# A change to a kernel

A Trainium2 kernel in Tile. Each change is traced through the code before it is run; then its result is given, and at the end why.

## The inputs

From the reference program:

~~~python
D_MODEL = 1024
BATCH = 1
SEQ = 1024
DEPTH = 2
CHUNK = 64
N_AB = (DEPTH + 1) // 2
N_C = DEPTH // 2
RMS_EPS = 1e-6
RG_WIDTH = D_MODEL
RG_BLOCKS = 16
RG_BLOCK = RG_WIDTH // RG_BLOCKS
RG_CONV = 4
RG_C = 8.0
HG_HEADS = 8
HG_DK = D_MODEL // HG_HEADS
HG_DV = D_MODEL // HG_HEADS
HG_KW = HG_HEADS * HG_DK
HG_VW = HG_HEADS * HG_DV
AB_SPLITS = (RG_WIDTH, RG_WIDTH, HG_KW, HG_KW, HG_VW, HG_VW)
AB_IN = sum(AB_SPLITS)
AB_OUT = RG_WIDTH + HG_VW
RW_HEAD = 64
RW_HEADS = D_MODEL // RW_HEAD
RW_WIDTH = RW_HEADS * RW_HEAD
RW_DECAY_LORA = 64
RW_AAA_LORA = 64
RW_GN_EPS = 64e-5
kernel_name = "hybrid_rglru_hgrn2_rwkv7_trunk"
_first_inputs = setup_inputs
_narrow_inputs = setup_inputs
~~~

The reference program's inputs, by name, type and shape:

~~~text
x: float32 [1, 1024, 1024]
pre_norm: float32 [2, 1024]
post_norm: float32 [2, 1024]
ab_w_in: float32 [1, 1024, 6144]
ab_w_out: float32 [1, 2048, 1024]
rg_conv_w: float32 [1, 4, 1024]
rg_conv_b: float32 [1, 1024]
rg_w_a: float32 [1, 16, 64, 64]
rg_b_a: float32 [1, 1024]
rg_w_x: float32 [1, 16, 64, 64]
rg_b_x: float32 [1, 1024]
rg_lambda: float32 [1, 1024]
hg_lower_bounds: float32 [3, 1024]
hg_out_norm: float32 [1, 128]
rw_mu: float32 [1, 6, 1024]
rw_w_in: float32 [1, 4, 1024, 1024]
rw_w_out: float32 [1, 1024, 1024]
rw_w0: float32 [1, 1024]
rw_w1: float32 [1, 1024, 64]
rw_w2: float32 [1, 64, 1024]
rw_a0: float32 [1, 1024]
rw_a1: float32 [1, 1024, 64]
rw_a2: float32 [1, 64, 1024]
rw_k_k: float32 [1, 1024]
rw_k_a: float32 [1, 1024]
rw_r_k: float32 [1, 16, 64]
rw_ln_w: float32 [1, 1024]
rw_ln_b: float32 [1, 1024]
~~~

## The kernel

This version passes the check below. Parts that the changes do not touch are left out, as marked.

~~~python
from contextlib import ExitStack
import concourse.bass as bass
import concourse.tile as tile
from concourse import mybir
from concourse.masks import make_identity
F32 = mybir.dt.float32
F32R = mybir.dt.float32r
U8 = mybir.dt.uint8
AF = mybir.ActivationFunctionType
ALU = mybir.AluOpType
AX = mybir.AxisListType
PSUM = bass.MemoryType.PSUM
DRAM = bass.MemoryType.DRAM
P = 128
S = 1024
D = 1024
KT = D // P
HALF = 512
# ... lines 19 to 21 left out
VECS = ["pre0", "pre1", "cw0", "cw1", "cw2", "cw3", "cb", "ba", "bx", "lam", "lb0", "lb1", "lb2",
        "mu0", "mu1", "mu2", "mu3", "mu4", "mu5", "w0", "a0", "kk", "ka", "rk"]
VIDX = {n: i * KT for i, n in enumerate(VECS)}
NV = len(VECS) * KT
class Net:
    def __init__(self, tc, ctx, a, out):
        self.tc, self.nc, self.ctx, self.a, self.out = tc, tc.nc, ctx, a, out
        self.const = ctx.enter_context(tc.tile_pool(name="const", bufs=1))
        self.dram = ctx.enter_context(tc.tile_pool(name="dram", bufs=1, space=DRAM))
# ... lines 31 to 36 stand in the diff
    def run(self, until=9):
        self.layer0()
        if until == 0:
            self.psx.close()
            return
        self.u1ctx = ExitStack()
        self.u1pool = self.u1ctx.enter_context(self.pool("u1", KT, side="right"))
        self.earlyx = ExitStack()
        self.early = self.earlyx.enter_context(self.pool("early", KT, side="right"))
        self.layer1_consts()
        with ExitStack() as cx:
            self.out0(cx)
        if until == 1:
            self.u1ctx.close()
# ... lines 51 to 61 stand in the diff
        nc, c = self.nc, self.const
        self.ident = c.tile([P, P], F32, name="ident")
        make_identity(nc, self.ident)
        self.vec = c.tile([P, NV], F32, name="vec")
        nc.sync.dma_start(out=self.vec, in_=self.a["vec"])
        self.mhalf = c.tile([P, 64], F32, name="mhalf")
# ... lines 68 to 73 left out
    def mask_from(self, pool, tmp, name, shape, conds):
# ... lines 75 to 83 left out
        for pat, base, cm in conds:
            nc.gpsimd.affine_select(out=view, in_=view, pattern=pat, compare_op=ALU.is_ge, fill=0.0,
                                    base=base, channel_multiplier=cm)
# ... lines 87 to 89 left out
    def weights(self, cx, name, units, bufs):
        self.wp = cx.enter_context(self.pool(name, bufs))
        self.order, self.ahead = list(units), None
    def load_unit(self):
        nc, i = self.nc, self.order.pop(0)
        parts = []
        for h in range(2):
            w = self.wp.tile([P, 1024], F32, name="w", bufs=2)
            nc.gpsimd.dma_start(out=w, in_=self.a["W"][i, :, h * 1024:(h + 1) * 1024])
            hi = self.wp.tile([P, 1024], F32R, name="wh")
            nc.scalar.copy(hi, w)
            lo = self.wp.tile([P, 1024], F32R, name="wl")
            nc.gpsimd.tensor_sub(lo, w, hi.bitcast(F32))
            parts.append((hi, lo))
        return parts
    def unit(self):
        w = self.ahead or self.load_unit()
        self.ahead = self.load_unit() if self.order else None
        return w
    def split(self, x, hi, lo, eng=None):
        self.nc.scalar.copy(hi, x)
        (eng or self.nc.vector).tensor_sub(lo, x, hi.bitcast(F32))
    def dense_t2(self, w, e, uh, ul, th):
        nc = self.nc
        ps = self.psd.tile([P, HALF], F32, name="mm")
        for k in range(KT):
            wh, wl = w[k // 4]
            c = k % 4 * 256 + e * P
            a, b = uh[th][k], ul[th][k]
            nc.tensor.matmul(ps, lhsT=wh[:, c:c + P], rhs=a, start=(k == 0), stop=False)
            nc.tensor.matmul(ps, lhsT=wh[:, c:c + P], rhs=b, start=False, stop=False)
            nc.tensor.matmul(ps, lhsT=wl[:, c:c + P], rhs=a, start=False, stop=(k == KT - 1))
            if k % 4 == 3:
                yield
        return ps
    def dense_t(self, *args):
        g = self.dense_t2(*args)
        try:
            while True:
                next(g)
        except StopIteration as e:
# ... lines 131 to 137 stand in the diff
            c = slice(k % 4 * 256, (k % 4 + 1) * 256)
            h, l = w[k // 4][0][:, c], w[k // 4][1][:, c]
            nc.tensor.matmul(ps, lhsT=a, rhs=h, start=(k == 0), stop=False)
            nc.tensor.matmul(ps, lhsT=a, rhs=l, start=False, stop=False)
            nc.tensor.matmul(ps, lhsT=b, rhs=h, start=False, stop=(k == KT - 1))
        return ps
# ... lines 144 to 159 left out
    def norm_rows(self, pool, x, sq):
# ... lines 161 to 163 left out
        return self.rstd(pool, ss, 1, 1.0 / D, EPS)
    def layer0(self):
        tc, nc, a = self.tc, self.nc, self.a
        with ExitStack() as cx:
            self.weights(cx, "wp0", [b + j for j in range(4) for b in (16, 20, 8, 12)]
                         + [b + j for j in range(4) for b in (0, 4)], 6)
            up = cx.enter_context(self.pool("u0", 2))
            u3 = lambda n: [up.tile([P, KT, HALF], F32R, name=n) for _ in range(2)]
            uh3, ul3 = u3("uh"), u3("ul")
            uh, ul = ([[t[:, k, :] for k in range(KT)] for t in u] for u in (uh3, ul3))
            with ExitStack() as c2:
                xp = c2.enter_context(self.pool("xp", 3))
                gain = xp.tile([P, D], F32, name="gain", bufs=1)
                for tt in range(8):
                    x = xp.tile([P, D], F32, name="x")
                    nc.sync.dma_start(out=x, in_=a["x"][tt * P:(tt + 1) * P, :])
                    if tt == 0:
                        nc.sync.dma_start(out=gain, in_=a["rows"][2:3, :].broadcast_to([P, D]))
                    sq = xp.tile([P, D], F32, name="sq", bufs=2)
                    r = self.norm_rows(xp, x, sq)
                    nc.vector.scalar_tensor_tensor(x, x, r, gain, ALU.mult, ALU.mult)
                    th, sl = tt // 4, slice(tt % 4 * P, (tt % 4 + 1) * P)
                    for kh in range(2):
                        ps = self.pss.tile([P, 4, P], F32, name="sm")
# ... lines 188 to 190 left out
                        ks = slice(kh * 4, kh * 4 + 4)
                        self.split(ps, uh3[th][:, ks, sl], ul3[th][:, ks, sl])
            with ExitStack() as c2:
                self.hgrn(c2, uh, ul)
            with ExitStack() as c2:
                self.rglru(c2, uh, ul)
    def hgrn(self, cx, uh, ul):
        tc, nc, a = self.tc, self.nc, self.a
        c = cx.enter_context(self.pool("hgc", 1))
        big = cx.enter_context(self.pool("hgbig", 3))
        hp = cx.enter_context(self.pool("hg", 2))
        stp = cx.enter_context(self.pool("hgst", 4))
# ... lines 203 to 219 left out
        for b in (1, 2, 4, 8, 16):
# ... lines 221 to 224 left out
            nc.vector.tensor_copy(lev[b].rearrange("p (c n) -> p c n", c=4),
                                  m.rearrange("p (o n) -> p o n", o=1).broadcast_to([P, 4, 64]))
        trees = []
        def dense():
            for j in range(4):
                VG = []
                for name in ("V", "G"):
                    w = self.unit()
                    VG.append([big.tile([P, 4, 256], F32, name=name) for _ in range(2)])
                    for tt in range(8):
                        ps = self.dense_n(w, uh, ul, tt)
                        o = VG[-1][tt // 4][:, tt % 4, :]
                        if name == "V":
                            nc.vector.tensor_copy(o, ps)
                        else:
                            sg = hp.tile([P, 256], F32, name="sg")
                            nc.scalar.activation(sg, ps, AF.Sigmoid)
                            nc.vector.tensor_mul(o, ps, sg)
                        yield
                wq = self.unit()
                wf = self.unit()
                st = [None, None]
                for th in range(2):
                    tr = []
                    for hd in range(2):
                        hh = 2 * j + hd
                        pq = yield from self.dense_t2(wq, hd, uh, ul, th)
                        sg = hp.tile([P, HALF], F32, name="sgq")
                        nc.scalar.activation(sg, pq, AF.Sigmoid)
                        Q = hp.tile([P, HALF], F32, name="Q", bufs=4)
                        nc.vector.tensor_mul(Q, pq, sg)
                        pf = yield from self.dense_t2(wf, hd, uh, ul, th)
                        F = hp.tile([P, HALF], F32, name="F", bufs=4)
                        nc.scalar.activation(F, pf, AF.Sigmoid)
# ... lines 259 to 265 left out
        for _ in dense():
# ... lines 267 to 271 left out
    def advance(gens):
        try:
            next(gens[0])
        except StopIteration:
            gens.pop(0)
    def hgrn_half(self, hp, stp, th, tr, st, diag, lev):
        nc = self.nc
        ST, tot = [], []
        for Q, F, K, V, G, row in tr:
            S_ = hp.tile([P, 4, P], F32, name="ST", bufs=4)
            nc.gpsimd.memset(S_, 0.0)
            ps = self.pss.tile([P, 4, P], F32, name="sm")
# ... lines 284 to 295 left out
                ps = self.pss.tile([P, 4, 64], F32, name="sm")
# ... lines 297 to 329 left out
        for i, (Q, F, K, V, G, row) in enumerate(tr):
            ps = self.pss.tile([P, 4, P], F32, name="sm")
# ... lines 332 to 335 left out
            pz = self.pss.tile([P, 4, P], F32, name="sm")
            for c in range(4):
                nc.tensor.matmul(pz[:, c, :], lhsT=KN[:, c, :], rhs=V[:, c, :], start=True, stop=True)
            po = self.pss.tile([P, 4, P], F32, name="sm")
# ... lines 340 to 361 left out
            ps = self.pss.tile([P, 4, P], F32, name="sm")
# ... lines 363 to 419 left out
                        ps = self.pss.tile([P, HALF], F32, name="sm")
# ... lines 421 to 453 left out
    def out0(self, cx):
# ... lines 455 to 461 left out
        mp = cx.enter_context(self.pool("mg", 16))
        rp = cx.enter_context(self.pool("rows", 1))
        self.mt = rp
        post = rp.tile([P, D], F32, name="post", bufs=1)
        nc.sync.dma_start(out=post, in_=a["rows"][0:1, :].broadcast_to([P, D]))
        for th in range(2):
# ... lines 468 to 476 left out
            Y = [rp.tile([P, D], F32, name="Y", bufs=4) for _ in range(4)]
            for dh in range(2):
                ps = [self.psd.tile([P, HALF], F32, name="mm") for _ in range(4)]
# ... lines 480 to 491 left out
                for t4 in range(4):
                    nc.scalar.copy(Y[t4][:, dh * HALF:(dh + 1) * HALF], ps[t4])
            for t4 in range(4):
                tt = th * 4 + t4
                y = Y[t4]
                x = rp.tile([P, D], F32, name="xr")
                nc.sync.dma_start(out=x, in_=a["x"][tt * P:(tt + 1) * P, :])
                sq = rp.tile([P, D], F32, name="sq1")
                r = self.norm_rows(rp, y, sq)
                nc.vector.scalar_tensor_tensor(y, y, r, post, ALU.mult, ALU.mult)
                nc.vector.tensor_add(y, y, x)
                nc.sync.dma_start(out=self.x1d[tt * P:(tt + 1) * P, :], in_=y)
                r = self.norm_rows(rp, y, sq)
                nc.vector.tensor_scalar(y, y, r, None, ALU.mult)
            for k in range(KT):
                ps = self.pss.tile([P, HALF], F32, name="sm")
                for t4 in range(4):
                    nc.tensor.transpose(ps[:, t4 * P:(t4 + 1) * P], Y[t4][:, k * P:(k + 1) * P], self.ident)
                o = 1 + th * HALF
                nc.scalar.mul(self.ut[k][:, o:o + HALF], ps, self.v("pre1", k))
            if th == 0:
                self.rmix = self.mixes(self.early, 0, 0)
# ... lines 514 to 519 left out
    def mixes(self, mp, p, th, eng=None):
        hi = [mp.tile([P, HALF], F32R, name=f"xh{th}") for _ in range(KT)]
        lo = [mp.tile([P, HALF], F32R, name=f"xl{th}") for _ in range(KT)]
        for k in range(KT):
            m = self.mt.tile([P, HALF], F32, name="mix", bufs=2)
            self.mix(p, k, th, m)
            self.split(m, hi[k], lo[k], eng)
        return hi, lo
    def layer1_consts(self):
        nc, c = self.nc, self.const
        self.egc = c.tile([P, 16, KT], F32, name="egc")
        self.bon = c.tile([P, 8, 2, KT], F32, name="bon")
# ... lines 532 to 540 left out
    def layer1_proj(self):
        tc, nc, a = self.tc, self.nc, self.a
        dt = lambda n, s: self.dram.tile(s, F32, name=n)
# ... lines 544 to 547 left out
        self.a12d = dt("a12d", [16, 2, 32, KT, 32])
        self.xb = dt("xb", [8, 64, 16, 48])
        self.ytd = dt("ytd", [16, P, HALF])
        self.vd = dt("vd", [S, D])
        self.vbd = dt("vbd", [S, D])
        self.gd = dt("gd", [S, D])
        both = lambda x, y: ((x[0], y[0]), (x[1], y[1]))
        with ExitStack() as cx:
            self.weights(cx, "wp2", range(32, 48), 4)
            mp = cx.enter_context(self.pool("mx", KT))
            with ExitStack() as c2:
                lp = c2.enter_context(self.pool("lora", 1))
                l2 = lp.tile([P, D], F32, name="l2")
                nc.sync.dma_start(out=l2, in_=a["lora2"])
                LT = lp.tile([P, S], F32, name="LT")
                with ExitStack() as c3:
                    self.mt = c3.enter_context(self.pool("mt", 2))
                    l1 = self.mt.tile([P, KT, P], F32, name="l1", bufs=1)
                    nc.sync.dma_start(out=l1, in_=a["lora1"])
                    hi, lo = both(self.rmix, self.mixes(mp, 0, 1))
                    def receptance(w, j, th):
                        for e2 in range(2):
                            ps = self.dense_t(w, e2, hi, lo, th)
                            o = self.mt.tile([P, HALF], F32, name="r")
                            nc.scalar.copy(o, ps)
                            nc.sync.dma_start(out=self.rd[2 * j + e2, :, th * HALF:(th + 1) * HALF], in_=o)
                    w = [self.unit(), self.unit()]
# ... lines 575 to 577 left out
                    k0 = self.mixes(mp, 1, 0)
                    for th in range(2):
                        sl = slice(th * HALF, (th + 1) * HALF)
                        ps = [self.pss.tile([P, HALF], F32, name="sm") for _ in range(2)]
                        for k in range(KT):
                            for i in range(2):
                                r = slice(i * 64, (i + 1) * 64)
                                m = self.mt.tile([P, HALF], F32, name="mix")
# ... lines 586 to 589 left out
                        nc.scalar.copy(LT[64:128, sl], ps[1][64:128, :])
                    for j in (2, 3):
                        w = self.unit()
                        for th in range(2):
                            receptance(w, j, th)
                    hi, lo = both(k0, self.mixes(mp, 1, 1))
                self.psx.close()
                self.earlyx.close()
                with ExitStack() as c3:
                    kp = c3.enter_context(self.pool("kp", 2))
                    self.sel = kp.tile([P, 2], F32, name="sel", bufs=1)
# ... lines 601 to 603 left out
                    rks = kp.tile([P, KT, 2], F32, name="rks", bufs=1)
                    nc.vector.memset(rks, 0.0)
                    rk = self.vec[:, VIDX["rk"]:VIDX["rk"] + KT]
                    nc.vector.tensor_copy(rks[0:64, :, 0], rk[0:64, :])
                    nc.vector.tensor_copy(rks[64:128, :, 1], rk[64:128, :])
                    cst = kp.tile([P, 8, 64], F32, name="cst", bufs=1)
                    nc.gpsimd.memset(cst, 1.0)
                    nc.gpsimd.memset(cst[:, :, 0:1], 0.0)
                    self.rks, self.cst, self.LT, self.l2 = rks, cst, LT, l2
# ... lines 613 to 618 stand in the diff
                            for e2 in range(2):
                                e = 2 * j + e2
                                pk = self.dense_t(w, e2, hi, lo, th)
# ... lines 622 to 679 stand in the diff
        sl = slice(th * HALF, (th + 1) * HALF)
        cs = slice(th * 8, (th + 1) * 8)
        es = slice(e * P, (e + 1) * P)
        t = lambda n, **kw: kp.tile([P, HALF], F32, name=n, **kw)
        c3 = lambda x: x.rearrange("p (c t) -> p c t", t=64)
        pw = self.pss.tile([P, HALF], F32, name="l")
        nc.tensor.matmul(pw, lhsT=l2[0:64, es], rhs=LT[0:64, sl], start=True, stop=True)
        pa = self.pss.tile([P, HALF], F32, name="l")
# ... lines 688 to 694 left out
        pn = self.pss.tile([P, 4, 2], F32, name="n")
# ... lines 696 to 703 left out
        rn = kp.tile([P, 4, 2], F32, name="rn")
        nc.vector.tensor_scalar(rn, pn, 1e-24, None, ALU.max)
        nc.vector.reciprocal(rn, rn)
        E1 = kp.tile([P, 8, 65], F32, name="E1")
# ... lines 708 to 711 left out
        yield
        pr = self.pss.tile([P, HALF], F32, name="n")
        for q in range(4):
            for h in range(2):
                nc.tensor.matmul(pr[64 * h:64 * h + 64, q * P:(q + 1) * P],
                                 lhsT=rn[:, q, h:h + 1].broadcast_to([P, 64]), rhs=self.ident, start=True, stop=True)
# ... lines 718 to 720 left out
        AR = kp.tile([P, 8, P], F32, name="AR", bufs=3)
# ... lines 722 to 724 left out
        nc.gpsimd.tensor_copy(self.egc[:, cs, e], E1[:, :, 64])
# ... lines 726 to 729 left out
        yield
        pb = self.pss.tile([P, 4, 2], F32, name="s")
        for q in range(4):
            nc.tensor.matmul(pb[:, q, :], lhsT=RK[:, q * P:(q + 1) * P], rhs=rks[:, e, :], start=True, stop=True)
        ps = self.pss.tile([P, 8, 64], F32, name="s")
        for c in range(8):
            for h in range(2):
                hs = slice(64 * h, 64 * h + 64)
                nc.tensor.matmul(ps[hs, c, :], lhsT=c3(BT)[hs, c, :], rhs=AR[hs, c, 0:64], start=True, stop=True)
        nc.vector.tensor_copy(self.bon[:, th * 4:(th + 1) * 4, :, e], pb)
        AB = kp.tile([P, 8, 64], F32, name="AB")
        nc.scalar.copy(AB, ps)
        nc.sync.dma_start(out=self.ard[cs, :, e, :].rearrange("c p t -> p c t"), in_=AR)
        for x, o in ((BT, (0, 64)), (KTt, (64, 0))):
            for h in range(2):
                hs = slice(64 * h, 64 * h + 64)
                nc.sync.dma_start(out=self.bkd[cs, hs, e, o[h]:o[h] + 64].rearrange("c p t -> p c t"), in_=c3(x)[hs])
        for h in range(2):
            for i in range(2):
                o = 64 * h + 32 * i
                nc.sync.dma_start(out=self.abd[cs, i * 16 + h * 8 + e].rearrange("c s t -> s c t"),
                                  in_=AB[o:o + 32, :, 32 * i:32 * i + 32])
            nc.sync.dma_start(out=self.a12d[cs, h, :, e, :].rearrange("c s t -> s c t"),
# ... lines 753 to 759 stand in the diff
        nc.gpsimd.memset(self.YI, 0.0)
        for d in range(2):
            for r in range(8):
# ... lines 763 to 774 stand in the diff
            return bass.AP(t.tensor, t.offset + off, [list(t.ap[0])] + dims)
        yield
        def solve(yo, nk, ao):
            for i in range(1, 16):
                n = i + 1
                kd = [[16, nk]] if nk > 1 else []
                k0 = [[0, nk]] if nk > 1 else []
                pr = fv(PR, 0, ([[8 * n, nk]] if nk > 1 else []) + [[n, 8], [1, n]])
                nc.vector.tensor_mul(pr, fv(YP, yo, kd + [[48, 8], [1, n]]),
                                     fv(BL, ao + i, k0 + [[0, 8], [32, n]]))
                yield
                nc.vector.tensor_reduce(fv(YP, yo + i, kd + [[48, 8]]), pr, AX.X, ALU.add)
                yield
        yield from solve(0, 1, 0)
        for q in range(4):
            pr = fv(PR, 0, [[256, 2], [16, 16], [1, 16]])
            nc.vector.tensor_mul(pr, fv(YP, q * 96, [[48, 2], [0, 16], [1, 16]]),
                                 fv(BL, 16, [[0, 2], [1, 16], [32, 16]]))
            yield
            nc.vector.tensor_reduce(YP[:, 2 * q:2 * q + 2, 16:32], pr, AX.X, ALU.add)
            yield
# ... lines 796 to 898 stand in the diff
                for h in range(2):
                    hs = slice(64 * h, 64 * h + 64)
                    nc.tensor.matmul(ps[h][:, q, :], lhsT=BK[hs, eg * 4 + q, :], rhs=GM[hs, h, eg * 4 + q, :],
                                     start=True, stop=True)
            for h in range(2):
                es = slice(eg * 4, eg * 4 + 4)
# ... lines 905 to 923 stand in the diff
        pv = lambda ps: ps.rearrange("p (e v) -> p e v", v=64)
# ... lines 925 to 962 stand in the diff
            hs = slice(64 * h, 64 * h + 64)
            src = (slice(ch * 64, (ch + 1) * 64), slice(h * HALF, (h + 1) * HALF))
            nc.sync.dma_start(out=V[hs], in_=self.vbd[src])
            nc.sync.dma_start(out=G[hs], in_=self.gd[src])
        nc.gpsimd.tensor_add(V, V, self.lnb)
        nc.gpsimd.tensor_mul(V, V, G)
        nc.gpsimd.tensor_mul(G, G, self.lnw)
        m = gp.tile([P, KT], F32, name="m8")
# ... lines 971 to 973 left out
        sq = gp.tile([P, HALF], F32, name="sq2", bufs=1)
        nc.scalar.activation(sq, y, AF.Square)
        va = gp.tile([P, KT], F32, name="va")
        nc.vector.tensor_reduce(va, g3(sq), AX.X, ALU.add)
        r = self.rstd2(gp, va, KT, 1.0 / 64, GN_EPS)
# ... lines 979 to 1020 stand in the diff
    w_in = f["ab_w_in"][0].reshape(KT, P, 24, 256).transpose(2, 1, 0, 3).reshape(24, P, 2048)
    w_out0 = f["ab_w_out"][0].reshape(4, 4, P, 2, 512).transpose(0, 3, 2, 1, 4).reshape(8, P, 2048)
    rw = f["rw_w_in"][0]
    vg = rw[2:].reshape(2, D, KT, 2, 64).transpose(0, 1, 3, 2, 4).reshape(2, D, D)
    rw = np.concatenate([rw[:2], vg], axis=0)
    rw = rw.reshape(4, KT, P, 4, 256).transpose(0, 3, 2, 1, 4).reshape(16, P, 2048)
    w_out1 = f["rw_w_out"][0].reshape(4, 2, 2, 64, D).transpose(0, 2, 1, 3, 4).reshape(D, D)
    w_out1 = w_out1.reshape(2, 4, P, 2, 512).transpose(0, 3, 2, 1, 4).reshape(4, P, 2048)
    W = np.concatenate([w_in, w_out0, rw, w_out1], axis=0)
    src = {"pre0": f["pre_norm"][0], "pre1": f["pre_norm"][1], "cb": f["rg_conv_b"][0], "ba": f["rg_b_a"][0],
# ... lines 1031 to 1041 left out
    rows = np.concatenate([f["post_norm"], f["pre_norm"][:1]])
    ln = np.stack([f["rw_ln_w"][0], f["rw_ln_b"][0]]).reshape(2, KT, 2, 64).transpose(0, 2, 1, 3).reshape(2, 2, HALF)
    arrays = {"x": f["x"][0], "W": W, "vec": vec, "gnorm": f["hg_out_norm"][0].reshape(P, 1),
              "rg_w_a": f["rg_w_a"][0], "rg_w_x": f["rg_w_x"][0], "lora1": lora1, "lora2": lora2, "rows": rows, "ln": ln}
    return {k: np.ascontiguousarray(v) for k, v in arrays.items()}
def kernel(**inputs):
    import concourse.bacc as bacc
    from concourse.bass_utils import run_bass_kernel_spmd
# ... lines 1050 to 1055 left out
    out = nc.dram_tensor("out_0", (S, D), F32, kind="ExternalOutput").ap()
    with tile.TileContext(nc) as tc:
        with ExitStack() as ctx:
            Net(tc, ctx, aps, out).run()
    r = run_bass_kernel_spmd(nc, [arrays], core_ids=[0])
    return r.results[0]["out_0"].reshape(1, S, D)
~~~

## The check

Each version is built for the chip and then run in the instruction-level simulator with its race detector on. The run must end, and the outputs must be finite and agree with the reference within bounds. A version can fail by a data race, a semaphore race, a deadlock, NaN or inf, wrong values, a read of memory that it has not written, or a refusal by the build. The simulator fills memory that was never written with NaN and refuses most reads of bytes that still belong to an earlier tile. Tile gives a tile its slot at its first write; tiles of one tag take their slots in the order in which the code first writes them, while other ready work may be reordered; a deadlock over slots is found when the kernel is built.

## Change 1, to the kernel above

~~~diff
--- before.py
+++ after.py
@@ -31,6 +31,7 @@
         self.psx = ExitStack()
         self.psd = self.psx.enter_context(self.pool("psd", 4, space=PSUM))
         self.pss = self.psx.enter_context(self.pool("pss", 4, space=PSUM))
+        self.dps = lambda: self.psd.tile([P, HALF], F32, name="mm")
         self.consts()
         self.mgd = self.dram.tile([2 * KT, P, S], F32, name="mgd")
         self.x1d = self.dram.tile([S, D], F32, name="x1d")
@@ -51,11 +52,6 @@
             self.psx.close()
             return
         self.layer1_proj()
-        self.psx.close()
-        if until == 2:
-            return
-        self.psb = self.ctx.enter_context(self.pool("psb", 1, space=PSUM))
-        self.layer1_chain()
     def pool(self, name, bufs, **kw):
         return self.tc.tile_pool(name=name, bufs=bufs, reuse_waits="tile", **kw)
     def consts(self):
@@ -131,7 +127,7 @@
             return e.value
     def dense_n(self, w, uh, ul, tt):
         nc = self.nc
-        ps = self.psd.tile([P, HALF], F32, name="mm")[:, 0:256]
+        ps = self.dps()[:, 0:256]
         sl = slice(tt % 4 * P, (tt % 4 + 1) * P)
         for k in range(KT):
             a, b = uh[tt // 4][k][:, sl], ul[tt // 4][k][:, sl]
@@ -613,6 +609,7 @@
                     self.psd = c3.enter_context(self.pool("psd2", 2, space=PSUM))
                     self.pss = c3.enter_context(self.pool("pss2", 2, space=PSUM))
                     run = []
+                    advance = lambda: [g for g in run if next(g, True) is None]
                     for j in range(4):
                         w = self.unit()
                         for th in range(2):
@@ -622,58 +619,135 @@
                                 R = kp.tile([P, HALF], F32, name="R", bufs=3)
                                 nc.sync.dma_start(out=R, in_=self.rd[e, :, th * HALF:(th + 1) * HALF])
                                 run.append(self.prep(kp, e, th, pk, R))
-                                run = [g for g in run if next(g, True) is None]
-                    while run:
-                        run = [g for g in run if next(g, True) is None]
-            self.psx = ExitStack()
-            self.psd = self.psx.enter_context(self.pool("psd3", 4, space=PSUM))
-            self.pss = self.psx.enter_context(self.pool("pss3", 4, space=PSUM))
-            self.mt = cx.enter_context(self.pool("mt2", 3))
-            self.iv = cx.enter_context(self.pool("iv", 2))
-            self.invert_consts()
-            nxt = [self.mixes(mp, 2, th, nc.gpsimd) for th in range(2)]
-            for p in (2, 3):
-                hi, lo = both(*nxt)
-                for j in range(4):
-                    w = self.unit()
-                    cs = slice(j * 256, (j + 1) * 256)
-                    for tt in range(8):
-                        ps = self.dense_n(w, hi, lo, tt)
-                        rs = slice(tt * P, (tt + 1) * P)
-                        o = self.mt.tile([P, 256], F32, name="vg")
-                        if p == 2:
-                            nc.scalar.copy(o, ps)
-                            nc.sync.dma_start(out=self.vd[rs, cs], in_=o)
-                            vb = self.mt.tile([P, 256], F32, name="vb", bufs=2)
-                            g4 = lambda x: x.rearrange("p (g v) -> p g v", v=64)
-                            b = self.bon[:, tt, j // 2, (j % 2) * 4:(j % 2) * 4 + 4]
-                            nc.gpsimd.tensor_mul(g4(vb), g4(o),
-                                                 b.rearrange("p (g o) -> p g o", o=1).broadcast_to([P, 4, 64]))
-                            nc.sync.dma_start(out=self.vbd[rs, cs], in_=vb)
-                        else:
-                            nc.scalar.activation(o, ps, AF.Sigmoid)
-                            nc.vector.tensor_mul(o, ps, o)
-                            nc.sync.dma_start(out=self.gd[rs, cs], in_=o)
-                    if p == 2 and j == 3:
-                        nxt = [self.mixes(mp, 3, th, nc.gpsimd) for th in range(2)]
-                        self.u1ctx.close()
-                        self.wo = self.ctx.enter_context(self.pool("wo", 4, side="right"))
-                        self.W = []
-                    if p == 3 and j > 1:
-                        self.output_weights(46 + j)
-                    if j % 2 == 0:
-                        i = (p - 2) * 4 + j
-                        for _ in zip(self.invert(i), self.invert(i + 1)):
-                            pass
-    def output_weights(self, i):
-        nc = self.nc
-        for h in range(2):
-            w = self.wp.tile([P, 1024], F32, name="w", bufs=2)
-            nc.gpsimd.dma_start(out=w, in_=self.a["W"][i, :, h * 1024:(h + 1) * 1024])
-            hi = self.wo.tile([P, 1024], F32R, name="woh")
-            lo = self.wo.tile([P, 1024], F32R, name="wol")
-            self.split(w, hi, lo, nc.gpsimd)
-            self.W.append((hi, lo))
+                                run = advance()
+                    self.mt = kp
+                    v0 = self.mixes(mp, 2, 0)
+                    run = advance()
+                    run = advance()
+                    v1 = self.mixes(mp, 2, 1)
+                    run = advance()
+                    hi, lo = both(v0, v1)
+            self.chain_phase(cx, mp, hi, lo)
+    def vpiece(self, w, hi, lo, j, tt):
+        nc = self.nc
+        ps = self.dense_n(w, hi, lo, tt)
+        rs, cs = slice(tt * P, (tt + 1) * P), slice(j * 256, (j + 1) * 256)
+        o = self.mt.tile([P, 256], F32, name="vg", bufs=3)
+        nc.scalar.copy(o, ps)
+        nc.sync.dma_start(out=self.vd[rs, cs], in_=o)
+        vb = self.mt.tile([P, 256], F32, name="vb", bufs=2)
+        g4 = lambda x: x.rearrange("p (g v) -> p g v", v=64)
+        b = self.bon[:, tt, j // 2, (j % 2) * 4:(j % 2) * 4 + 4]
+        nc.gpsimd.tensor_mul(g4(vb), g4(o), b.rearrange("p (g o) -> p g o", o=1).broadcast_to([P, 4, 64]))
+        nc.sync.dma_start(out=self.vbd[rs, cs], in_=vb)
+    def gpiece(self, w, hi, lo, j, tt):
+        nc = self.nc
+        ps = self.dense_n(w, hi, lo, tt)
+        rs, cs = slice(tt * P, (tt + 1) * P), slice(j * 256, (j + 1) * 256)
+        o = self.mt.tile([P, 256], F32, name="vg", bufs=3)
+        nc.scalar.activation(o, ps, AF.Sigmoid)
+        nc.vector.tensor_mul(o, ps, o)
+        nc.sync.dma_start(out=self.gd[rs, cs], in_=o)
+    def chain_phase(self, cx, mp, hi, lo):
+        nc, a = self.nc, self.a
+        both = lambda x, y: ((x[0], y[0]), (x[1], y[1]))
+        self.mp = mp
+        self.psb = cx.enter_context(self.pool("psb", 1, space=PSUM))
+        self.nd = 0
+        def dps():
+            self.nd += 1
+            return self.bank("pd" if self.nd % 2 else "pe")
+        self.dps = dps
+        self.big = big = cx.enter_context(self.pool("cb", 1))
+        self.cc = [cx.enter_context(self.pool("cc0", 1))]
+        self.mt = cx.enter_context(self.pool("mt2", 2))
+        ivx = ExitStack()
+        self.iv = ivx.enter_context(self.pool("iv", 2))
+        self.invert_consts()
+        self.merges = []
+        self.solves = [self.solve_pairs(i) for i in (0, 2, 4, 6)]
+        self.SV, self.YTc, self.G, self.Y, self.yd = {}, {}, {}, {}, self.dram.tile([16, P, HALF], F32, name="yd")
+        for j in range(4):
+            w = self.unit()
+            for tt in range(8):
+                self.vpiece(w, hi, lo, j, tt)
+                self.background(4)
+                if j == 3 and tt == 4:
+                    g0 = self.mixes(mp, 3, 0, nc.gpsimd)
+        g1 = self.mixes(mp, 3, 1, nc.gpsimd)
+        self.u1ctx.close()
+        self.cc.append(cx.enter_context(self.pool("cc1", 1, side="right")))
+        hi, lo = both(g0, g1)
+        self.chain_consts()
+        self.values(0)
+        nc.gpsimd.memset(self.SV[0][0:64, 0], 0.0)
+        nc.gpsimd.memset(self.SV[0][64:128, 1], 0.0)
+        for _ in self.gram(0):
+            pass
+        self.dps = lambda: self.bank("po")
+        def gates():
+            for j in range(4):
+                w = self.unit()
+                for tt in range(8):
+                    self.gpiece(w, hi, lo, j, tt)
+                    yield
+        def output():
+            for tt in range(8):
+                yield from self.project(tt)
+        self.fill = gates()
+        for ch in range(16):
+            if ch == 9:
+                while self.solves or self.merges:
+                    self.background(8)
+                ivx.close()
+                self.gp = cx.enter_context(self.pool("gp", 2))
+                self.output_consts()
+                self.output_weights()
+                for c in range(2):
+                    self.norm(c)
+                    self.turn(c)
+                self.fill = output()
+            if ch + 1 < 16:
+                self.values(ch + 1)
+                gr = self.gram(ch + 1)
+            else:
+                gr = iter(())
+            for stage in self.chain(ch):
+                self.background(4)
+                next(gr, None)
+                if ch > 0:
+                    next(self.fill, None)
+            for _ in gr:
+                pass
+        self.norm(15)
+        self.turn(15)
+        for _ in self.fill:
+            pass
+    def background(self, n):
+        for _ in range(n):
+            if not self.solves:
+                break
+            if next(self.solves[0], True) is not None:
+                self.solves.pop(0)
+        if self.merges and next(self.merges[0], True) is not None:
+            self.merges.pop(0)
+    def solve_pairs(self, i):
+        for _ in zip(self.invert(i), self.invert(i + 1)):
+            yield
+        self.merges += [self.merge(ch) for ch in range(2 * i, 2 * i + 4)]
+    def output_weights(self):
+        nc = self.nc
+        self.W = {}
+        for dh in range(2):
+            for kg in range(2):
+                for h in range(2):
+                    w = self.wp.tile([P, 1024], F32, name="w", bufs=2)
+                    nc.gpsimd.dma_start(out=w, in_=self.a["W"][48 + kg * 2 + dh, :, h * 1024:(h + 1) * 1024])
+                    for q in range(2):
+                        hi = self.mp.tile([P, HALF], F32R, name=f"xh{dh}")
+                        lo = self.mp.tile([P, HALF], F32R, name=f"xl{dh}")
+                        self.split(w[:, q * HALF:(q + 1) * HALF], hi, lo, nc.gpsimd)
+                        self.W[kg * 4 + h * 2 + q, dh] = hi, lo
     def prep(self, kp, e, th, pk, R):
         nc = self.nc
         LT, l2, rks, cst = self.LT, self.l2, self.rks, self.cst
@@ -753,7 +827,7 @@
                               in_=AB[64 * h:64 * h + 32, :, 32:64])
     def invert_consts(self):
         nc, iv = self.nc, self.iv
-        self.YT = [iv.tile([P, KT, 64], F32, name=f"YT{i}", bufs=1) for i in range(4)]
+        self.YT = [iv.tile([P, KT, 64], F32, name=f"YT{i}", bufs=1) for i in range(2)]
         for t in self.YT:
             nc.gpsimd.memset(t, 0.0)
         self.YI = iv.tile([P, 8, 48], F32, name="YI", bufs=1)
@@ -763,12 +837,12 @@
                 nc.gpsimd.memset(self.YI[64 * d:64 * d + 64, r, 8 * d + r:48:32], 1.0)
     def invert(self, cp):
         nc, iv = self.nc, self.iv
-        BL = iv.tile([P, 1024], F32, name="BL", bufs=4)
+        BL = iv.tile([P, 1024], F32, name="BL")
         for d in range(2):
             nc.sync.dma_start(out=BL[64 * d:64 * d + 64],
                               in_=self.abd[2 * cp:2 * cp + 2].rearrange("c m s t -> (c m) (s t)"))
         nc.gpsimd.memset(BL[:, 0:1024:33], 1.0)
-        YP = iv.tile([P, 8, 48], F32, name="YP", bufs=3)
+        YP = iv.tile([P, 8, 48], F32, name="YP")
         nc.gpsimd.tensor_copy(YP, self.YI)
         PR = iv.tile([P, 512], F32, name="PR")
         def fv(t, off, dims):
@@ -796,103 +870,90 @@
         yield from solve(16, 2, 528)
         for d in range(2):
             nc.sync.dma_start(out=self.xb[cp, :, 8 * d:8 * d + 8, :], in_=YP[64 * d:64 * d + 64])
-        for c in range(2):
-            ch = 2 * cp + c
-            YT = self.YT[ch % 4]
-            for i in range(2):
-                for h in range(2):
-                    m = c * 32 + i * 16 + h * 8
-                    xv = self.xb[cp, m:m + 8].rearrange("e r t -> r e t")
-                    o = 64 * h + 32 * i
-                    nc.sync.dma_start(out=YT[o:o + 16, :, 32 * i:32 * i + 32], in_=xv[:, :, 0:32])
-                    nc.sync.dma_start(out=YT[o + 16:o + 32, :, 32 * i + 16:32 * i + 32], in_=xv[:, :, 32:48])
-            A12 = iv.tile([P, KT, 32], F32, name="A12", bufs=2)
+        yield
+    def merge(self, ch):
+        nc, iv, cp = self.nc, self.iv, ch // 2
+        YT = self.YT[ch % 2]
+        for i in range(2):
             for h in range(2):
-                nc.sync.dma_start(out=A12[64 * h:64 * h + 32], in_=self.a12d[ch, h])
-            X1 = iv.tile([P, KT, 32], F32, name="X1", bufs=2)
-            F = iv.tile([P, KT, 32], F32, name="F", bufs=2)
-            nc.vector.transpose(X1.rearrange("p e t -> p (e t)"), YT[:, :, 0:32])
-            ps = self.pss.tile([P, KT, 64], F32, name="sm")
-            for e in range(KT):
-                for h in range(2):
-                    r, r2 = slice(64 * h, 64 * h + 32), slice(64 * h + 32, 64 * h + 64)
-                    nc.tensor.matmul(ps[r2, e, 0:32], lhsT=A12[r, e, :], rhs=X1[r, e, :], start=True, stop=True)
+                m = ch % 2 * 32 + i * 16 + h * 8
+                xv = self.xb[cp, m:m + 8].rearrange("e r t -> r e t")
+                o = 64 * h + 32 * i
+                nc.sync.dma_start(out=YT[o:o + 16, :, 32 * i:32 * i + 32], in_=xv[:, :, 0:32])
+                nc.sync.dma_start(out=YT[o + 16:o + 32, :, 32 * i + 16:32 * i + 32], in_=xv[:, :, 32:48])
+        A12 = iv.tile([P, KT, 32], F32, name="A12", bufs=1)
+        for h in range(2):
+            nc.sync.dma_start(out=A12[64 * h:64 * h + 32], in_=self.a12d[ch, h])
+        yield
+        X1 = iv.tile([P, KT, 32], F32, name="X1", bufs=1)
+        F = iv.tile([P, KT, 32], F32, name="F", bufs=1)
+        nc.vector.transpose(X1.rearrange("p e t -> p (e t)"), YT[:, :, 0:32])
+        yield
+        ps = self.bank("pi").rearrange("p (e t) -> p e t", t=64)
+        for e in range(KT):
             for h in range(2):
-                r2 = slice(64 * h + 32, 64 * h + 64)
-                nc.scalar.copy(F[r2], ps[r2, :, 0:32])
-            ps = self.pss.tile([P, KT, 64], F32, name="sm")
-            for e in range(KT):
-                for h in range(2):
-                    r, r2 = slice(64 * h, 64 * h + 32), slice(64 * h + 32, 64 * h + 64)
-                    nc.tensor.matmul(ps[r, e, 0:32], lhsT=F[r2, e, :], rhs=YT[r2, e, 32:64], start=True, stop=True)
+                r, r2 = slice(64 * h, 64 * h + 32), slice(64 * h + 32, 64 * h + 64)
+                nc.tensor.matmul(ps[r2, e, 0:32], lhsT=A12[r, e, :], rhs=X1[r, e, :], start=True, stop=True)
+        for h in range(2):
+            r2 = slice(64 * h + 32, 64 * h + 64)
+            nc.scalar.copy(F[r2], ps[r2, :, 0:32])
+        yield
+        ps = self.bank("pi").rearrange("p (e t) -> p e t", t=64)
+        for e in range(KT):
             for h in range(2):
-                r = slice(64 * h, 64 * h + 32)
-                nc.scalar.copy(YT[r, :, 32:64], ps[r, :, 0:32])
-            nc.sync.dma_start(out=self.ytd[ch], in_=YT.rearrange("p e t -> p (e t)"))
-        yield
-    def layer1_chain(self):
-        tc, nc, a = self.tc, self.nc, self.a
-        with ExitStack() as cx:
-            big = cx.enter_context(self.pool("cb", 1))
-            self.cc = cx.enter_context(self.pool("cc", 2))
-            self.gp = cx.enter_context(self.pool("gp", 2))
-            gm = big.tile([P, P], F32, name="gm")
-            for lo_, base in ((0, 0), (64, 64)):
-                m = big.tile([P, P], F32, name="mask_g")
-                mv = m.rearrange("p (a b) -> p a b", b=64)
-                nc.gpsimd.memset(m, 1.0)
-                nc.gpsimd.affine_select(out=mv, in_=mv, pattern=[[1, 2], [1, 64]], compare_op=ALU.is_ge, fill=0.0,
-                                        base=base - 1, channel_multiplier=-1)
-                nc.vector.tensor_copy(gm[lo_:lo_ + 64, :], m[lo_:lo_ + 64, :])
-            self.gm = gm
-            rows = []
-            for i in range(2):
-                r = big.tile([P, HALF], F32, name=f"ln{i}")
-                for h in range(2):
-                    nc.sync.dma_start(out=r[64 * h:64 * h + 64], in_=a["ln"][i, h:h + 1, :].broadcast_to([64, HALF]))
-                rows.append(r)
-            self.lnw, self.lnb = rows
-            self.post = big.tile([P, D], F32, name="post1")
-            nc.sync.dma_start(out=self.post, in_=a["rows"][1:2, :].broadcast_to([P, D]))
-            self.SV, self.YTc = {}, {}
-            self.values(0)
-            nc.gpsimd.memset(self.SV[0][0:64, 0], 0.0)
-            nc.gpsimd.memset(self.SV[0][64:128, 1], 0.0)
-            info = {0: self.gram(0)}
-            self.wo = cx.enter_context(self.pool("wo2", 4))
-            self.wp = cx.enter_context(self.pool("wr4", 2))
-            for i in (50, 51):
-                self.output_weights(i)
-            for ch in range(16):
-                if ch + 1 < 16:
-                    self.values(ch + 1)
-                y = self.chain(ch, info.pop(ch))
-                if ch + 1 < 16:
-                    info[ch + 1] = self.gram(ch + 1)
-                self.outp(ch, y)
-    BANKS = {"pg": ("g", 2), "pt": ("t", 1), "pq": ("t", 1), "pc": ("c", 2), "py": ("y", 1), "po": ("o", 2)}
+                r, r2 = slice(64 * h, 64 * h + 32), slice(64 * h + 32, 64 * h + 64)
+                nc.tensor.matmul(ps[r, e, 0:32], lhsT=F[r2, e, :], rhs=YT[r2, e, 32:64], start=True, stop=True)
+        for h in range(2):
+            r = slice(64 * h, 64 * h + 32)
+            nc.scalar.copy(YT[r, :, 32:64], ps[r, :, 0:32])
+        nc.sync.dma_start(out=self.ytd[ch], in_=YT.rearrange("p e t -> p (e t)"))
+    def chain_consts(self):
+        nc, big = self.nc, self.big
+        gm = big.tile([P, P], F32, name="gm")
+        for lo_, base in ((0, 0), (64, 64)):
+            m = big.tile([P, P], F32, name="mask_g")
+            mv = m.rearrange("p (a b) -> p a b", b=64)
+            nc.gpsimd.memset(m, 1.0)
+            nc.gpsimd.affine_select(out=mv, in_=mv, pattern=[[1, 2], [1, 64]], compare_op=ALU.is_ge, fill=0.0,
+                                    base=base - 1, channel_multiplier=-1)
+            nc.vector.tensor_copy(gm[lo_:lo_ + 64, :], m[lo_:lo_ + 64, :])
+        self.gm = gm
+    def output_consts(self):
+        nc, a = self.nc, self.a
+        rows = []
+        for i in range(2):
+            r = self.gp.tile([P, HALF], F32, name=f"ln{i}", bufs=1)
+            for h in range(2):
+                nc.sync.dma_start(out=r[64 * h:64 * h + 64], in_=a["ln"][i, h:h + 1, :].broadcast_to([64, HALF]))
+            rows.append(r)
+        self.lnw, self.lnb = rows
+        self.post = self.gp.tile([P, D], F32, name="post1", bufs=1)
+        nc.sync.dma_start(out=self.post, in_=a["rows"][1:2, :].broadcast_to([P, D]))
+    BANKS = {"pg": ("g", 2), "pt": ("t", 1), "pq": ("t", 1), "pi": ("t", 1), "pc": ("c", 2), "py": ("y", 1),
+             "po": ("o", 2), "pd": ("o", 2), "pe": ("g", 2)}
     def bank(self, name):
         tag, n = self.BANKS[name]
         return self.psb.tile([P, HALF], F32, name=name, tag=tag, bufs=n)
     def values(self, ch):
         nc = self.nc
-        SV = self.SV[ch] = self.cc.tile([P, 2, KT, 64], F32, name="SV")
+        SV = self.SV[ch] = self.cc[ch % 2].tile([P, 2, KT, 64], F32, name="SV")
         for h in range(2):
             o = 64 - 64 * h
             nc.sync.dma_start(out=SV[o:o + 64, h].rearrange("p e v -> p (e v)"),
                               in_=self.vd[ch * 64:(ch + 1) * 64, h * HALF:(h + 1) * HALF])
-        YT = self.YTc[ch] = self.cc.tile([P, KT, 64], F32, name="YTc")
+        YT = self.YTc[ch] = self.cc[ch % 2].tile([P, KT, 64], F32, name="YTc")
         nc.sync.dma_start(out=YT.rearrange("p e t -> p (e t)"), in_=self.ytd[ch])
     def gram(self, ch):
         nc = self.nc
-        GM = self.cc.tile([P, 2, KT, P], F32, name="GM")
+        GM = self.cc[ch % 2].tile([P, 2, KT, P], F32, name="GM")
         for h in range(2):
             hs = slice(64 * h, 64 * h + 64)
             nc.sync.dma_start(out=GM[hs, h], in_=self.ard[ch, hs])
-        BK = self.cc.tile([P, KT, P], F32, name="BK", bufs=1)
+        BK = self.big.tile([P, KT, P], F32, name="BK")
         nc.sync.dma_start(out=BK, in_=self.bkd[ch])
-        RB = self.cc.tile([P, KT, 64], F32, name="RB")
+        RB = self.cc[ch % 2].tile([P, KT, 64], F32, name="RB")
         bc = lambda x, n: x.rearrange("p (o t) -> p o t", o=1).broadcast_to([n, 4, x.shape[-1]])
+        yield
         for eg in range(2):
             ps = [self.bank("pg").rearrange("p (q t) -> p q t", t=P) for _ in range(2)]
             for q in range(4):
@@ -905,19 +966,20 @@
                 b, k = slice(64 * h, 64 * h + 64), slice(64 - 64 * h, 128 - 64 * h)
                 nc.vector.tensor_mul(GM[k, h, es, :], ps[h][k], bc(self.gm[k, :], 64))
                 nc.vector.tensor_mul(RB[b, es, :], ps[h][b, :, 64:128], bc(self.gm[b, 64:128], 64))
-        BS = self.cc.tile([P, KT, P], F32, name="BS", bufs=1)
+            yield
+        BS = self.big.tile([P, KT, P], F32, name="BS")
         eg_ = self.egc[:, ch, :].rearrange("p (e o) -> p e o", o=1).broadcast_to([P, KT, P])
         nc.gpsimd.tensor_mul(BS, BK, eg_)
-        NK = self.cc.tile([P, KT, P], F32, name="NK")
+        NK = self.cc[ch % 2].tile([P, KT, P], F32, name="NK")
         for eg in range(2):
             ps = self.bank("pt").rearrange("p (q t) -> p q t", t=P)
             for q in range(4):
                 nc.tensor.transpose(ps[:, q, :], BS[:, eg * 4 + q, :], self.ident)
             nc.scalar.copy(NK[:, eg * 4:eg * 4 + 4, :], ps)
-        return GM, RB, NK
-    def chain(self, ch, info):
-        nc = self.nc
-        GM, RB, NK = info
+        self.G[ch] = GM, RB, NK
+    def chain(self, ch):
+        nc = self.nc
+        GM, RB, NK = self.G.pop(ch)
         SV, YT = self.SV.pop(ch), self.YTc.pop(ch)
         H = [slice(0, 64), slice(64, 128)]
         eh = [(e, h) for e in range(KT) for h in range(2)]
@@ -925,38 +987,44 @@
         ps = pv(self.bank("pc"))
         for e, h in eh:
             nc.tensor.matmul(ps[H[h], e, :], lhsT=GM[:, h, e, 0:64], rhs=SV[:, h, e, :], start=True, stop=True)
-        B = self.cc.tile([P, KT, 64], F32, name="B")
+        B = self.cc[ch % 2].tile([P, KT, 64], F32, name="B")
         nc.scalar.copy(B, ps)
         py = pv(self.bank("py"))
         for e, h in eh:
             nc.tensor.matmul(py[H[h], e, :], lhsT=GM[:, h, e, 64:128], rhs=SV[:, h, e, :], start=(e == 0), stop=False,
                              skip_group_check=True)
         if ch < 15:
-            se = self.cc.tile([P, KT, 64], F32, name="se")
+            se = self.cc[ch % 2].tile([P, KT, 64], F32, name="se")
             for h in range(2):
                 eg = self.egc[H[h], ch, :].rearrange("p (e o) -> p e o", o=1).broadcast_to([64, KT, 64])
                 nc.gpsimd.tensor_mul(se[H[h]], SV[H[h], h], eg)
+        yield
         ps = pv(self.bank("pc"))
         for e, h in eh:
             nc.tensor.matmul(ps[H[h], e, :], lhsT=YT[H[h], e, :], rhs=B[H[h], e, :], start=True, stop=True)
         for h in range(2):
             (nc.scalar.copy if h else nc.vector.tensor_copy)(SV[H[h], h], ps[H[h]])
+        yield
         if ch < 15:
             ps = pv(self.bank("pc"))
             for e, h in eh:
                 nc.tensor.matmul(ps[H[h], e, :], lhsT=NK[:, e, H[h]], rhs=SV[:, h, e, :], start=True, stop=True)
             for h in range(2):
                 nc.vector.tensor_add(self.SV[ch + 1][H[h], h], ps[H[h]], se[H[h]])
+        yield
         for e, h in eh:
             nc.tensor.matmul(py[H[h], e, :], lhsT=RB[H[h], e, :], rhs=SV[H[h], h, e, :], start=False, stop=(e == KT - 1),
                              skip_group_check=True)
-        y = self.gp.tile([P, HALF], F32, name="y")
+        y = self.cc[ch % 2].tile([P, HALF], F32, name="B")
         nc.scalar.copy(y, py.rearrange("p e v -> p (e v)"))
-        return y
-    def outp(self, ch, y):
+        nc.sync.dma_start(out=self.yd[ch], in_=y)
+        yield
+    def norm(self, ch):
         nc, gp = self.nc, self.gp
         g3 = lambda x: x.rearrange("p (g v) -> p g v", v=64)
         bc = lambda x: x.rearrange("p (g o) -> p g o", o=1).broadcast_to([P, KT, 64])
+        y = gp.tile([P, HALF], F32, name="yn")
+        nc.sync.dma_start(out=y, in_=self.yd[ch])
         V = gp.tile([P, HALF], F32, name="V1")
         G = gp.tile([P, HALF], F32, name="G1")
         for h in range(2):
@@ -979,42 +1047,53 @@
         nc.gpsimd.tensor_mul(g3(G), g3(G), bc(r))
         nc.vector.tensor_mul(y, y, G)
         nc.vector.tensor_add(y, y, V)
-        p = ch % 2
+        self.Y[ch] = y
+    def turn(self, ch):
+        nc, y, p = self.nc, self.Y.pop(ch), ch % 2
         if p == 0:
-            self.yh = gp.tile([P, KT, P], F32R, name="yh")
-            self.yl = gp.tile([P, KT, P], F32R, name="yl")
+            self.yh = self.wp.tile([P, KT, P], F32R, name="yh", tag="wh")
+            self.yl = self.wp.tile([P, KT, P], F32R, name="yl", tag="wl")
         ps = self.bank("pq")
         for q in range(4):
             nc.tensor.transpose(ps[:, q * P:(q + 1) * P], y[:, q * P:(q + 1) * P], self.ident)
         T = slice(64 * p, 64 * p + 64)
         self.split(ps.rearrange("p (k t) -> p k t", t=64), self.yh[:, :, T], self.yl[:, :, T])
-        if p == 0:
-            return
-        tt = ch // 2
+    def project(self, tt):
+        nc, gp = self.nc, self.gp
         sl = slice(tt * P, (tt + 1) * P)
         yh, yl = self.yh, self.yl
         ss = gp.tile([P, 2], F32, name="ss2")
-        o = gp.tile([P, D], F32, name="o", bufs=1)
-        x1 = gp.tile([P, D], F32, name="x1", bufs=1)
+        o = self.wp.tile([P, D], F32, name="o", tag="wh")
+        x1 = self.wp.tile([P, D], F32, name="x1", tag="wl")
         nc.sync.dma_start(out=x1, in_=self.x1d[sl, :])
         for dh in range(2):
             ds = slice(dh * HALF, (dh + 1) * HALF)
             po = self.bank("po")
             for k in range(KT):
-                wh, wl = self.W[((k // 4) * 2 + dh) * 2 + k % 4 // 2]
-                h, l = wh[:, (k % 2) * 512:(k % 2 + 1) * 512], wl[:, (k % 2) * 512:(k % 2 + 1) * 512]
+                h, l = self.W[k, dh]
                 nc.tensor.matmul(po, lhsT=yh[:, k, :], rhs=h, start=(k == 0), stop=False)
                 nc.tensor.matmul(po, lhsT=yh[:, k, :], rhs=l, start=False, stop=False)
                 nc.tensor.matmul(po, lhsT=yl[:, k, :], rhs=h, start=False, stop=(k == KT - 1))
+                if k == 3:
+                    if tt < 7 and (tt, dh) != (6, 1):
+                        self.norm(2 * tt + 2 + dh)
+                    yield
             nc.scalar.copy(o[:, ds], po)
             sq = gp.tile([P, HALF], F32, name="sq2", bufs=1)
             nc.scalar.activation(sq, o[:, ds], AF.Square, accum_out=ss[:, dh:dh + 1])
+            if dh == 0:
+                yield
         s1 = gp.tile([P, 1], F32, name="s1")
         nc.vector.tensor_add(s1, ss[:, 0:1], ss[:, 1:2])
         r = self.rstd2(gp, s1, 1, 1.0 / D, EPS)
         nc.vector.scalar_tensor_tensor(o, o, r, self.post, ALU.mult, ALU.mult)
         nc.vector.tensor_add(x1, x1, o)
         nc.sync.dma_start(out=self.out[sl, :], in_=x1)
+        if tt < 7:
+            self.turn(2 * tt + 2)
+            if tt < 6:
+                self.turn(2 * tt + 3)
+        yield
 def pack(inputs):
     import numpy as np
     f = {k: np.asarray(v) for k, v in inputs.items()}
~~~

### Trace

1. The diff, in order.
   - Init: `self.dps` becomes a lambda over `self.psd`, tag "mm"; `dense_n` takes its bank from it.
   - `run` loses `psx.close()`, `psb` and `layer1_chain`.
   - Key phase: `advance` lambda; the drain `while run` becomes three calls around `v0`, `v1` (pool `kp`, tag "mix"; pool `mx`, tags xh/xl).
   - `vpiece`, `gpiece`, `chain_phase`: PSUM pool `psb`; pools cb, cc0, cc1, mt2, iv, gp.
   - `background`, `solve_pairs`, `merge`: solves and merges interleaved; YT 4→2, BL 4→2, YP 3→2, A12/X1/F 1.
   - `output_weights` goes into `mx` slots; `yh`/`yl`/`o`/`x1` go into tags wh/wl.
   - `gram` and `chain` become generators; `outp` splits into `norm`, `turn`, `project`; y goes through DRAM `yd`.

2. PSUM banks. `psx` is closed before `c3`, and psd2/pss2 close with `c3`. `psb` then holds g2 + t1 + c2 + y1 + o2 = 8 banks, which is all of them. "pd" is on o, "pe" on g, "pi" on t. No tile of g or t is held over a yield. `py` is held across three yields but is alone on y. `po` in `project` is held across the yield at `k == 3`, while `norm` takes no PSUM and gates are finished by then. The Trainium skill's PSUM page says `first_mm` clears only its own bank × quadrants, so a group open in o is not disturbed by matmuls in c, g or t.

3. Does the fixed number of `advance()` calls finish every `prep`? The last generator gets one next in the loop and three after it. Printed yields are two: after E1, and after `egc`. That needs three nexts, and four are given. One further yield in lines 688 to 694 would still finish on the fourth. More lies in unprinted lines and is not guessed. Closed on the printed lines; `bon`, `abd`, `bkd`, `ard` are then written before `vpiece` and `invert`.

4. Mix buffers. `v0` takes xh0/xl0 after the last key dense is issued. `g0` comes after `vpiece` j=3, tt=4, while th=0 is read only for tt 0..3, so its readers are earlier in the code. `g1` follows the last piece. Weights: `range(32, 48)` is 16 units: 4 receptance, 4 key, 4 value, 4 gate. The count agrees.

5. Are the `ytd` reads behind their writes?
   - `invert` yields 1 + 30 + 8 + 30 + 1 = 70. `zip` stops on the first one's 71st next; the second stands at its last yield with no code after it.
   - A pair costs 71 nexts. The value phase gives 32 × 4 = 128. Pair 0 ends in call 18; merge steps run in calls 18 to 32, which is 15 steps. At four steps a merge, chunks 0, 1 and 2 are complete and 3 lacks one step.
   - `values(0)` and `values(1)` are safe. Chunk 3 completes in ch 0, first stage; it is read at ch 2.
   - Pair 2 ends at next 142, chain call 4. Merge 4 ends in call 7 (ch 1), read at ch 3; merge 7 ends at call 19 (ch 4), read at ch 6.
   - Pair 4 ends at next 213, chain call 22. Merge 8 ends at call 25; `values(8)` comes after call 28. Merge 9 ends at call 29; `values(9)` comes after call 32.
   - At ch 9 everything is drained before `values(10)`, then `ivx.close()`. Every read follows its write in the code.

6. YT with two tiles: could stale blocks survive? The DMAs rewrite rows 0:16 cols 0:32, rows 16:32 cols 16:32, and likewise for the second block; the copy rewrites rows 0:32 cols 32:64. The other blocks stay zero from the memset. Only one merge runs at a time, so single A12, X1 and F slots never have two holders. The first use of `ps` reads only `[r2, :, 0:32]`, which the matmuls wrote.

7. Parity pools. `values(ch + 1)` takes SV and YTc of the slot of ch−1, whose chain is fully issued. GM, RB and NK follow the same rule. BK and BS are single; `gram` is drained each trip. `B` is read in stage 2 and `y` takes the same tag in stage 4, so the order of holders is B, y, B. State half `H[h]` of SV[ch+1] is written by `tensor_add`, the other half by DMA; ch 0 has the memsets. `self.G[ch]` is set at the end of `gram`, before its pop.

8. Gates and output. `chain` yields 4 times, also for ch 15. Gates: ch 1..8 gives 32 nexts = 32 pieces, so `gd` is complete before `norm(0)`. `project` yields 4 times; ch 9..15 gives 28 = tt 0..6. `norm(2 * tt + 2 + dh)`: ch 9 takes 2 and 3; ch 15 takes only 14, and `yd[14]` was written in the trip before. Turns 14 (end of tt 6) and 15 (after the loop) precede `project(7)`. At most two `yn` are alive against 2 slots.

9. Weight layout. `48 + kg * 2 + dh`, half h, quarter q gives k = kg·4 + h·2 + q, matching the pack transpose (kg, dh, P, 4, 512). Eight tiles per tag xh0, xl0, xh1, xl1 meet 8 slots whose gate readers are earlier. Tag wh is written yh, o, yh, o; four slots suffice. The engines are legal: gpsimd splits read SBUF only, `turn` splits PSUM with scalar and vector.

10. Space in the value phase, bytes per partition: wp2 40960, mx 65536, u1 8 × 4128 = 33024 (1025 words if the base column is one), cb 9216, cc0 24576, mt2 9216, iv 24064, printed consts 2560. Sum 209152 of about 208 KiB, which the Trainium skill's SBUF page gives as usable. About 3,700 bytes remain for unprinted constants. It fits on the printed lines, narrowly. After u1 closes, cc1 is smaller than u1. gp is about 22.5 KiB in place of iv's 23.5, plus the room u1 left. The `kp` total gains 4096 and cannot be formed.

11. Pool order: iv is on top of the left side when closed, cc1 is on the right after u1 closed; gp opens after. No holder waits for a later release.

12. Weighing: the riskiest new access is the read of `ytd[ch]` in `values`, closed by the counts of step 5 and the drain at `if ch == 9`. What remains is the narrow space and the unprinted yields of `prep`. No printed line shows a fault, so the forecast is that the version passes.

Verdict before the run: it passes the check (chance of passing: 80 in 100).

### Result

The version passed the check.

## Why change 1 passed

A near version produced NaN or inf:

~~~text
NonfiniteError: xb_8338 has 4096 nan elements, 100%
~~~

From that version to this one:

~~~diff
--- before.py
+++ after.py
@@ -871,4 +871,5 @@
         for d in range(2):
             nc.sync.dma_start(out=self.xb[cp, :, 8 * d:8 * d + 8, :], in_=YP[64 * d:64 * d + 64])
+        yield
     def merge(self, ch):
         nc, iv, cp = self.nc, self.iv, ch // 2
~~~

The most fragile place is the end of `invert`, which `solve_pairs` drives with `zip(self.invert(i), self.invert(i + 1))`. By Python's rule, `zip` stops as soon as its first generator ends and does not advance the second again.

With the last `yield`, each `invert` yields 1 + 30 + 8 + 30 + 1 = 70 times. On the 70th round both generators issue their `self.xb` DMAs. The 71st next ends the first, and the second has nothing left to do.

The near version lacks that line. Its first generator issues its DMAs and ends on the 70th next. The second stays at its 69th yield, after the last `tensor_reduce`, and `xb[i + 1]` is never written. `solve_pairs` still queues merges for chunks `2 * i` to `2 * i + 3`, so the later two read that block.

The message fits: `xv[:, :, 0:32]` holds 8 × 16 × 32 = 4096 elements, all NaN, as the simulator fills unwritten memory. Likely the first reader is `merge(2)`, since the message does not name it. The old body ended in a `yield` too, after its merge loop. Splitting that loop into `merge` made a new `yield` necessary behind the DMAs.

The order of `ytd` holds as well: chunks 0 to 2 are merged in the value phase, and the rest before their `values` call.

The trace in hindsight. Step 5 decided it: it counts 70 yields and says the second generator "stands at its last yield with no code after it", which is exactly what the near version loses. Recounted and right are the 71 nexts per pair, the 15 merge steps in the value phase, the 28 output nexts, and 209152 bytes with about 3,700 left. Step 3 rested on left-out lines for further yields in `prep`, and step 10 on a guessed u1 tile size, unprinted constants and a `kp` total it could not form. The pass settles that the build found space and that whatever `prep` left undone, if anything, did not spoil the checked outputs. It settles nothing about the chip.

To carry over. When a generator driven by `zip` is split or shortened, check that every generator after the first has issued its last writes before the first one ends, and that a `yield` stands behind those writes.
